# A change to a kernel

A Trainium2 kernel in raw Bass. Each change is traced through the code before it is run; then its result is given, and at the end why.

## The inputs

From the reference program:

~~~python
D_MODEL = 1024
BATCH = 1
SEQ = 512
DEPTH = 1
D_PLE = 256
HEAD_DIM = 64
ROPE_DIM = HEAD_DIM // 4
ROPE_THETA = 500000.0
N_HEADS_A = 8
N_HEADS_B = 8
WIDTH_A = N_HEADS_A * HEAD_DIM
WIDTH_B = N_HEADS_B * HEAD_DIM
N_IDX_HEADS = 8
IDX_DIM = 64
TOPK_MAX = 256
Q_BLOCK = 128
EPS = 1e-6
NEG = -1e30
SPLITS = (WIDTH_A, HEAD_DIM, HEAD_DIM, WIDTH_A,
          N_IDX_HEADS * IDX_DIM, IDX_DIM, N_IDX_HEADS,
          WIDTH_B, WIDTH_B, WIDTH_B, N_HEADS_B, WIDTH_B)
D_IN = sum(SPLITS)
DEPTH_2 = 2
GRID_W = 64
CTX_LEN = 256
D_MIX = D_MODEL
BRANCH_W = D_MIX // 2
A_HEADS = 8
A_QK = BRANCH_W // (2 * A_HEADS)
A_V = 2 * A_QK
CONV_W = 3
C_HEADS = 8
C_HEAD_DIM = BRANCH_W // C_HEADS
NA_KH = 8
NA_KW = 16
D_GROUPS = 8
D_GROUP_W = BRANCH_W // D_GROUPS
ROPE_BASE = 10000.0
N_EVEN = (DEPTH_2 + 1) // 2
N_ODD = DEPTH_2 // 2
EVEN_IN = 8 * BRANCH_W
ODD_IN = 6 * BRANCH_W
_drawn_inputs = setup_inputs
def setup_inputs(seed=0):
    out = dict(first_inputs(seed))
    for name, value in second_inputs(seed + 1).items():
        if name != "x":
            out[name + "_2"] = value
    return out
def setup_inputs(seed=0):
    import zlib
    import numpy as np
    out = dict(_drawn_inputs(seed))
    spreads = {}
    factors = {'g_post': 13.034,
     'g_ple': 17.108,
     'lam_a_2': 64.0,
     'subln_a_2': 34.301,
     'rpb_c_2': 38.17,
     'b_mod_2': 7.485,
     'norm_pre_2': 2.787,
     'norm_post_2': 3.896}
    for name, (base, spread) in spreads.items():
        noise = np.random.default_rng([zlib.crc32(name.encode()), seed]).standard_normal(out[name].shape)
        drawn = base * np.exp(spread * noise) if base else spread * noise
        out[name] = __import__('jax').numpy.asarray(drawn.astype(out[name].dtype))
    for name, factor in factors.items():
        out[name] = (out[name] * factor).astype(out[name].dtype)
    return out
~~~

## The kernel

This version passes the check below. Parts that the changes do not touch are left out, as marked.

~~~python
from contextlib import ExitStack
import numpy as np
import concourse.bass as bass
from concourse import mybir
F32 = mybir.dt.float32
F32R = mybir.dt.float32r
ALU = mybir.AluOpType
ACT = mybir.ActivationFunctionType
AX = mybir.AxisListType
P = 128
S = 512
L = 256
D = 1024
NK = D // P
ST = S // P
LT = L // P
# ... lines 17 to 24 left out
ROOM = 4
# ... lines 26 to 40 left out
WINDOW = 256
# ... lines 42 to 46 left out
UNITS = {}
_n = 0
for _name, _k in STREAM:
    UNITS[_name] = list(range(_n, _n + _k))
    _n += _k
N_UNITS = _n
GRANULES = []
# ... lines 54 to 182 left out
        self.tiles, self.keys, self.maps, self.wide = tiles, keys, maps, wide
# ... lines 184 to 192 left out
def build(nc, dram, out):
    with ExitStack() as ctx:
# ... lines 195 to 199 left out
        XH, XL = (sb(n, [P, NK, S], F32R) for n in ("x_high", "x_low"))
        CH, CL = (sb(n, [P, NK, L], F32R) for n in ("ctx_high", "ctx_low"))
# ... lines 202 to 204 left out
        BH, BL = (sb(n, [P, 4, S], F32R) for n in ("b_high", "b_low"))
# ... lines 206 to 212 left out
        TAB = sb("tables_sb", [P, 2, S])
# ... lines 214 to 220 left out
        MA = sb("merge_a", [P, NK, S])
# ... lines 222 to 228 left out
        CHA, CLA = (t[:, :, :].rearrange("p (a two) n -> p a (two n)", two=2) for t in (CH, CL))
# ... lines 230 to 238 left out
        PS = ctx.enter_context(nc.psum_tensor("psum", [P, 8 * 512], F32))
# ... lines 240 to 248 left out
        def sig(name):
            if name not in named:
                named[name] = sem(name)
            return named[name]
        def tile_in(t):
            return sig(f"x_in{t}" if t < ST else f"ctx_in{t - ST}")
        before, begun, tile_norm = {}, {}, {}
# ... lines 256 to 289 left out
        fed, ended = {"i": [], "ab": [], "n": [], "e": []}, {}
# ... lines 291 to 295 left out
        def consumed(eng, key):
            b, n = fills[key]
            eng.wait_ge(bank_free[b], n + 1)
# ... lines 299 to 312 left out
        ATT = {
# ... lines 314 to 322 left out
        def prep_of(name, pr):
            return PREPS[name] + pr
        def query_place(p):
            return QM[:, p % 4, 0, :], QM[:, p % 4, 1, :]
# ... lines 327 to 331 left out
        INDEX = [(pr, t, hh) for pr in range(HEADS // 2) for t in range(1, ST) for hh in range(2)]
# ... lines 333 to 335 left out
        EVEN = [(x, pr, t, hh) for pr in range(HEADS // 2) for x, n in ((False, LT), (True, ST))
# ... lines 337 to 356 left out
        A_QI = arena(7712, 4, S)
        A_SCW = arena(7712, 3, S)
        A_SC = arena(9760, 3, S)
# ... lines 360 to 367 left out
        ROPE_A = ([("keys", A_KF[:, 0, :], K_SWAPPED)]
                  + [(c, q[:, j, :], A_SWAPPED[:, j, :]) for c, q in (("qi", A_QI), ("qa", A_QA)) for j in range(4)])
# ... lines 370 to 382 left out
        G_CX = arena(9216, LT, D)
        G_X3N = [MA[:, 0:2, :].rearrange("p a n -> p (a n)"), arena(5120, D), TAB.rearrange("p a n -> p (a n)"),
                 MA[:, 2:4, :].rearrange("p a n -> p (a n)")]
        rows_of = lambda tiles: [tiles[:, t, :] for t in range(tiles.shape[1])]
        G_T = arena(8192, 4, S)
        E_Q = arena(0, 4, S + L)
        E_V = arena(3072, LT + ST, 512)
# ... lines 390 to 419 left out
        E_O = arena(6144, ST + LT, D)
# ... lines 421 to 423 left out
        N_V = arena(2048, ST + LT, 512)
        N_B = arena(5120, 9, WINDOW)
# ... lines 426 to 441 left out
        PAIR_BIAS = lambda h: N_B[:, 4 * (h % 2):4 * (h % 2) + 4, :].rearrange("p t n -> p (t n)")
# ... lines 443 to 445 left out
        def _(pe):
# ... lines 447 to 454 left out
            def open_two(key, b):
                open_bank(key, b)
                if count[b + 1]:
                    pe.wait_ge(bank_free[b + 1], count[b + 1])
                tied[b + 1] = (bank_free[b], count[b])
# ... lines 460 to 466 stand in the diff
                return open_bank(key, pool[0][n % len(pool[0])])
            def fills_bank(mm, key):
                mm.then_inc(bank_full[fills[key][0]], 1)
            used, tied, unit_read = [0], {}, set()
            by_k = lambda hi, lo, n: [(hi[:, k, :], lo[:, k, :]) for k in range(n)]
            X, C, B, CA = (by_k(*p) for p in ((XH, XL, NK), (CH, CL, NK), (BH, BL, 4), (CHA, CLA, 4)))
            split = lambda name: lambda k: pe.wait_ge(sig(name), k + 1)
            turned = lambda name: lambda k: consumed(pe, (name, k))
            due = []
            def tiles(chunk, k, x, c=None, part="xc"):
                units, spec = UNITS[chunk], SPEC[chunk]
                u = units[k]
                pe.wait_ge(w_hi, u + 1)
                pe.wait_ge(w_lo, u + 1)
                wh, wl = PLACE[u]
                mine = [i for i, s in enumerate(spec) if s[0][-1] in part or ("x" in part and s[0][-1] != "c")]
                gives_back = part == "xc" or u in unit_read
                unit_read.add(u)
                for i in mine:
                    kind, j, a, b = spec[i]
                    n_tiles = 2 if chunk in NARROW else len(spec)
                    key, kk = (chunk, i % n_tiles), k * len(spec) // n_tiles + i // n_tiles
                    first, last = kk == 0, kk == len(units) * len(spec) // n_tiles - 1
                    acc = next_bank(key) if first else BANK[fills[key][0]]
                    hi, lo = (c if kind.endswith("c") else x)[kk]
                    if kind == "fc":
                        one, two = slice(a, a + P), slice(a + P, b)
                        for n, (w, r) in enumerate(((wh, hi), (wh, lo), (wl, hi))):
                            pe.matmul(acc[:, 0:L], w[:, one], r, start=(first and n == 0), stop=False)
                        passes = ((wh[:, two], hi), (wh[:, two], lo), (wl[:, two], hi))
                        o = acc[:, L:2 * L]
                    elif kind == "f":
                        passes = ((wh[:, a:b], hi), (wh[:, a:b], lo), (wl[:, a:b], hi))
                        o = acc[0:b - a, :]
                    else:
                        rows = slice(P * j, P * j + P)
                        passes = ((hi[:, rows], wh[:, a:b]), (hi[:, rows], wl[:, a:b]),
                                  (lo[:, rows], wh[:, a:b]))
                        o = acc[:, 0:b - a]
                    for n, (l, r) in enumerate(passes):
                        mm = pe.matmul(o, l, r, start=(first and n == 0 and kind != "fc"),
                                       stop=(last and n == len(passes) - 1))
                    if last:
                        fills_bank(mm, key)
                        bk, n = fills[key]
                        if i == mine[-1] and gives_back:
                            unit_done[u] = (bank_full[bk], n + 1)
                    elif i == mine[-1] and gives_back:
                        used[0] += 1
                        mm.then_inc(w_used, 1)
                        unit_done[u] = (w_used, used[0])
                    yield
            def slim(chunk):
                units = UNITS[chunk]
                for part, x in enumerate((X, C)):
                    key = (chunk, part)
                    acc = open_bank(key, 6 + part)
                    for k in range(NK):
# ... lines 525 to 531 left out
                        for n, (l, r) in enumerate(((wh, hi), (wh, lo), (wl, hi))):
                            mm = pe.matmul(o, l, r, start=k == 0 and n == 0, stop=k == NK - 1 and n == 2)
                        if k == NK - 1:
# ... lines 535 to 543 left out
            def unit(chunk, k, x, c=None, part="xc"):
                for _ in tiles(chunk, k, x, c, part):
                    pass
            def stream(*chunks):
                for chunk in chunks:
                    for k in range(len(UNITS[chunk])):
                        yield from tiles(chunk, k, X)
            def feed(phase, pieces, n):
                before = set(unit_done)
                for _ in range(n):
                    next(pieces, None)
                new = set(unit_done) - before
                fed[phase].append(max(new) if new else (fed[phase] or [-1])[-1])
                for chunk, units in UNITS.items():
                    if units[-1] in new:
                        ended[chunk] = (phase, len(fed[phase]) - 1)
                while closed:
                    closed_at[closed.pop(0)] = (phase, len(fed[phase]) - 1)
            def modulate(layer, i, half):
                g = GRANULE["m", (layer, i), half]
                pe.wait_ge(raw_in[g % 2], 16 * (g // 2 + 1))
                key = (f"mod{layer}_{i}", 0)
# ... lines 566 to 595 left out
            def gemm(chunk, x, c=None, ready=None, midway=None, part="xc"):
                n = len(UNITS[chunk])
                for k in range(n):
                    if ready:
                        ready(k)
                    unit(chunk, k, x, c, part)
                    if chunk in GUEST and k in (1, 5):
                        modulate(*GUEST[chunk], int(k > 1))
                    if k == min(3, n - 2):
                        turn_due()
                    if k == 5 and midway:
                        midway()
                if chunk in GUEST and GUEST[chunk][1] < 4:
                    due.append(GUEST[chunk])
# ... lines 610 to 637 left out
            def turns(name, tiles, src, ks):
                for k in ks:
                    acc = next_bank((name, k))
                    for t in range(tiles):
                        mm = pe.transpose(acc[:, P * t:P * t + P], src[t][:, P * k:P * k + P], ident)
                    fills_bank(mm, (name, k))
            def turn_pairs(name, src, pairs=range(NK // 2)):
                for p in pairs:
                    acc = next_bank((name, p))
                    for k in range(2):
                        for t in range(LT):
# ... lines 649 to 651 left out
            def score_pair(keys, banks, prep, t, kh, kl, more=()):
                pe.wait_ge(sig("qm"), prep + 1)
                qh, ql = (q[:, P * t:P * t + P] for q in query_place(prep))
                accs = [open_bank(key, bank)[:, 0:kh.shape[-1]] for key, bank in zip(keys, banks)]
# ... lines 656 to 665 left out
            accs = [next_bank(("xT", k)) for k in range(NK)]
            for t in range(ST):
                pe.wait_ge(sig("xn"), t + 1)
                for k in range(NK):
# ... lines 670 to 672 left out
            gemm("keys", X, ready=turned("xT"))
            gemm("qi", X)
            unit("qa", 0, X)
            unit("qa", 1, X)
# ... lines 677 to 684 left out
            for k in range(2, NK):
                unit("qa", k, X)
            pe.wait_ge(sig("ki_split"), 2)
            pool[0] = UPPER
            pieces, n_pieces = stream("qb", "kb"), 2 * 4 * NK
            for first in range(0, len(INDEX), 4):
                for i in (first, first + 2):
                    pr, t, _ = INDEX[i]
                    w = P * (t + 1)
                    b = (i + 2) % 4
                    score_pair([("i", i), ("i", i + 1)], (b, b + 1), prep_of("i", pr), t,
# ... lines 696 to 700 left out
            gemm("ga", X)
            pool[0] = (5, 6, 7, 4, 2, 3)
            gemm("gb", X)
            pool[0] = (0, 1, 2, 3, 5, 6)
            gemm("vb", X)
            def score_both(s):
# ... lines 707 to 719 left out
                accs = score_pair(keys, (s % 3, (s + 1) % 3), prep_of(name, pr), t, kh, kl, more=name == "b")
# ... lines 721 to 727 left out
            def turn_both(s):
# ... lines 729 to 732 left out
                for kt in range(ATT[name].tile(i) + 1):
                    mm = pe.transpose(acc[:, P * kt:P * kt + P], A_P[:, i % 4, P * kt:P * kt + P], ident)
                fills_bank(mm, key)
            def values_both(n):
                name, d = BOTH_DUOS[n]
# ... lines 738 to 743 stand in the diff
                    for hh in range(2):
                        head = 2 * pr + hh
                        v = A_VW[:, kt, 0:64] if name == "a" else A_VB[:, kt, 64 * head:64 * head + 64]
# ... lines 747 to 754 stand in the diff
                if s >= 8 and s % 2 == 0:
                    values_both((s - 8) // 2)
                if s < len(BOTH) and s % 2 == 0:
# ... lines 758 to 763 left out
            gemm("mb0", X)
            gemm("mb1", X)
            gemm("ba0", B, ready=split("oa_lo"))
            gemm("ba1", B)
            gemm("bb0", CA, ready=split("ob_lo"))
# ... lines 769 to 773 left out
            gemm("bb1", CA, ready=turn_input)
            gemm("wo0", X, ready=split("mrg_lo"))
            by_tiles("wo1", X)
            gemm("ple0", B, ready=turned("pT"))
            gemm("ple1", B)
            def behind(name, src, turning, summing, done):
                def ready(k):
                    if k in (1, 2):
                        pool[0] = turning
                        turns(name, ST, src, range(2 * k + 2, 2 * k + 4))
                        pool[0] = summing
                    done(k)
                return ready
# ... lines 787 to 790 left out
            gemm("pg0", X, ready=behind("x1T", rows_of(M_X), (4, 5), pool[0], turned("x1T")))
            pe.wait_ge(sig("cn"), LT)
# ... lines 793 to 800 left out
            by_tiles("pg1", X, last_pair)
            def gate_rows(layer, parts=(4, 5)):
                for i in parts:
                    consumed(pe, (f"mod{layer}_{i}", 0))
# ... lines 805 to 809 left out
            pe.wait_ge(sig("cT_lo"), NK // 2)
            pool[0] = (5, 7)
            for k in range(NK):
                unit("e_q", k, X, C, "c")
            pool[0] = (4, 6)
            for k in range(4):
                unit("e_k", k, X, C, "c")
# ... lines 817 to 820 left out
            for k in range(4, NK):
                unit("e_k", k, X, C, "c")
            pool[0] = (5, 7, 1, 2)
            gemm("e_q", X, C, ready=behind("x2T", G_XN, (3, 0), pool[0], split("x2T_lo")), part="x")
            pool[0] = (3, 0, 4, 6)
            gemm("e_k", X, C, part="x")
            for k in range(NK):
                pool[0] = (5, 7, 1, 2, 4, 6)
                unit("e_v", k, X, C)
# ... lines 830 to 843 left out
            def turn_even(s, c):
# ... lines 845 to 847 left out
                for kt in range(c, min(keys_of(s) // P, c + 4)):
                    mm = pe.transpose(acc[:, P * (kt - c):P * (kt - c) + P], map_place(s, 0)[:, P * kt:P * kt + P], ident)
                fills_bank(mm, key)
            def values_even(d):
# ... lines 852 to 855 left out
                if d == 0:
                    for i in range(ST + LT):
# ... lines 858 to 860 left out
                for kt in range(n):
                    for hh in range(2):
                        head = 2 * pr + hh
                        mm = pe.matmul(acc[64 * hh:64 * hh + 64, 0:P], E_V[:, kt, 64 * head:64 * head + 64],
                                       E_PT[:, 2 * (d % 2) + hh, P * kt:P * kt + P], start=kt == 0, stop=kt == n - 1)
# ... lines 866 to 883 left out
            unit("gc", 0, X, C)
            turn_even(n - 3, 4)
            unit("gc", 1, X, C)
            turn_even(n - 2, 0)
            values_even(n // 2 - 2)
            unit("gc", 2, X, C)
            turn_even(n - 2, 4)
            unit("gc", 3, X, C)
            turn_even(n - 1, 0)
            unit("gc", 4, X, C)
            turn_even(n - 1, 4)
            for k in range(5, NK):
                unit("gc", k, X, C)
                if k == 5:
                    values_even(n // 2 - 1)
                if k >= 5:
                    for i in range(2 * (k - 5), 2 * (k - 5) + 2):
                        pe.wait_ge(sig("sq"), i + 1)
# ... lines 902 to 911 stand in the diff
                    gate_rows(0, (5,))
# ... lines 913 to 951 stand in the diff
                keys = [("n", "S", 2 * d + hh) for hh in range(2)]
                accs = [open_bank(key, 2 * (d % 2) + hh) for hh, key in enumerate(keys)]
                qh, ql = (q[:, P * t:P * t + P] for q in query_place(prep_of("n", pr)))
# ... lines 955 to 964 left out
                qm_last[prep_of("n", pr)] = keys[-1]
# ... lines 966 to 973 left out
                    mm = pe.transpose(acc[:, P * n:P * n + P], p[:, P * n:P * n + P], ident)
                fills_bank(mm, key)
            def values_near(d):
# ... lines 977 to 982 stand in the diff
                acc = open_bank(key, 5)
                for n, v in enumerate(near_values(t)):
                    for hh in range(2):
# ... lines 986 to 1002 left out
            gemm("ud", X)
            gate_rows(1)
            gemm("dft", B, ready=turned("ud"))
# ... lines 1006 to 1011 left out
            mixed = [(KH[:, k, 0:S], KL[:, k, 0:S]) for k in range(4)] + X[4:]
            gemm("oo0", mixed, ready=split("nix_lo"))
            for t in range(ST):
                rows = slice(P * t, P * t + P)
                acc = next_bank(("oo1", t))
                for k, u in enumerate(UNITS["oo1"]):
# ... lines 1018 to 1021 left out
                    for n, (l, w) in enumerate(((hi, wh), (hi, wl), (lo, wh))):
                        mm = pe.matmul(acc[:, :], l[:, rows], w, start=k == 0 and n == 0, stop=k == NK - 1 and n == 2)
# ... lines 1024 to 1027 left out
        def _(pool):
            def low_weights(first, last):
                for u in range(first, last + 1):
# ... lines 1031 to 1034 left out
                    pool.tensor_tensor(PLACE[u][1], RAW[:, g % 2, u % 4, :],
                                       PLACE[u][0].bitcast(F32), ALU.subtract).then_inc(w_lo, 1)
            def low_query(name, pr):
                p = prep_of(name, pr)
                high, out = query_place(p)
                pool.wait_ge(sig("qm_hi"), p + 1)
                pool.wait_ge(sig("qm"), p)
                pool.tensor_tensor(out, QUERIES[name][:, pr, :], high.bitcast(F32), ALU.subtract).then_inc(sig("qm"), 1)
            at = UNITS["gb"][-1] + ROOM
            low_weights(0, at - 1)
            low_query("a", 0)
            low_weights(at, UNITS["vb"][-1] + ROOM - 1)
            at = UNITS["vb"][-1] + ROOM
            for s in range(len(BOTH)):
# ... lines 1049 to 1051 left out
                if s:
                    low_weights(at, fed["ab"][s - 1] + ROOM)
                    at = max(at, fed["ab"][s - 1] + ROOM + 1)
# ... lines 1055 to 1063 left out
            last = UNITS["n_v"][-1] + ROOM - 1
            low_weights(at, UNITS["n_v"][1])
            low_query("n", 0)
            low_weights(UNITS["n_v"][2], last)
            at = last + 1
            for s in range(ATT["n"].steps):
                if s % 8 == 2 and s // 8 < 3:
                    low_query("n", s // 8 + 1)
                if s:
                    low_weights(at, fed["n"][s - 1] + ROOM)
                    at = max(at, fed["n"][s - 1] + ROOM + 1)
# ... lines 1075 to 1077 left out
        def _(sp):
# ... lines 1079 to 1137 left out
            for g in range(N_GRANULES):
# ... lines 1139 to 1166 left out
                elif g >= 2:
                    _, mod, half = GRANULES[g - 2]
# ... lines 1169 to 1181 left out
        def _(act):
            at = [0]
            def high(upto):
                while at[0] <= min(upto, N_UNITS - 1):
                    u = at[0]
                    g = granule_of(u)
                    if u % 4 == 0:
                        act.wait_ge(raw_in[g % 2], 16 * (g // 2 + 1))
                    if before_in_place[u] is not None:
                        act.wait_ge(*unit_done[before_in_place[u]])
                    act.copy(PLACE[u][0], RAW[:, g % 2, u % 4, :]).then_inc(w_hi, 1)
                    at[0] += 1
            def ahead(chunk):
                high(UNITS[chunk][-1] + ROOM - 1)
            def link(ins):
                n = act_step[0] = act_step[0] + 1
                ins.then_inc(sig("act_step"), 1)
                act.wait_ge(sig("act_step"), n)
            act_step = [0]
            def rms(name, n, src, ready, junk, c=SSQ, each=False):
                squares_summed, b = stage("squares_summed", name, n)
                for t in range(n):
                    ready(t)
# ... lines 1205 to 1224 left out
            def guest_rows(mod):
                layer, i = mod
                key = (f"mod{layer}_{i}", 0)
# ... lines 1228 to 1242 left out
            def prep(name, pr, q):
                p = prep_of(name, pr)
                if place_before(name, p) is not None:
                    filled(act, qm_last[place_before(name, p)])
                act.copy(query_place(p)[0], q).then_inc(sig("qm_hi"), 1)
# ... lines 1248 to 1256 left out
            for k in range(NK):
                if k < ROOM:
# ... lines 1259 to 1274 left out
            link(act.activation(W1, Z, ACT.Abs))
# ... lines 1276 to 1281 left out
            for hh in range(2):
                act.copy(CT[64 * hh:64 * hh + HEADS, :], A_F[0:HEADS, 1, :]).then_inc(sig("ct_hi"), 1)
            def prep_i(pr):
# ... lines 1285 to 1293 stand in the diff
                if c == "qi":
                    high(UNITS["qa"][5])
                    act.wait_ge(sig("rope_a_out"), 1)
# ... lines 1297 to 1302 left out
            def prep_b(pr):
                consumed(act, ("qb", pr))
                prep("b", pr, A_QB[:, pr, :])
            for n, i in enumerate(INDEX_SUMS):
                pr, t, hh = INDEX[i]
# ... lines 1308 to 1315 stand in the diff
                frees(act.activation(A_R[:, n % 2, 0:w], ps[:, 0:w], ACT.Relu), ("i", i))
                if ended["qb"] == ("i", n - 1):
                    for j in range(4):
                        ps = filled(act, ("qb", j))
                        frees(act.activation(A_QB[:, j, :], ps[:, :], ACT.Copy, scale=0.125), ("qb", j))
# ... lines 1321 to 1331 left out
            ahead("vb")
            for t in range(ST):
                ps = filled(act, ("vb", t))
                frees(act.copy(A_VB[:, t, :], ps[:, :]), ("vb", t))
            guest_rows(GUEST["vb"])
# ... lines 1337 to 1377 left out
            for s in range(len(BOTH) + 8):
# ... lines 1379 to 1387 left out
                if 1 <= s <= len(BOTH):
                    high(fed["ab"][s - 1] + ROOM)
# ... lines 1390 to 1394 left out
            next_unit = UNITS["mb0"][0] + ROOM
# ... lines 1396 to 1403 left out
            for j in range(NK):
# ... lines 1405 to 1462 left out
            rms("cx", LT, lambda t: G_CX[:, t, :], lambda t: act.wait_ge(sig(f"ctx_in{t}"), 16), M_JUNK, c=8)
# ... lines 1464 to 1548 left out
            def values_even(d):
                x, pr, t, _ = EVEN[2 * d]
# ... lines 1551 to 1580 left out
            high(fed["e"][2 * n - 1] + ROOM)
            turned_even(n - 3, 4)
            high(gate_units[0] + ROOM)
            turned_even(n - 2, 0)
            values_even(n // 2 - 2)
            high(gate_units[1] + ROOM)
            turned_even(n - 2, 4)
            high(gate_units[2] + ROOM)
            turned_even(n - 1, 0)
            high(gate_units[3] + ROOM)
# ... lines 1591 to 1595 left out
            high(gate_units[3] + ROOM)
            for n, i in enumerate(SIX):
                ps = filled(act, ("ms", i))
                frees(act.activation(E_RS[:, i, :], ps[:, :], ACT.Ln, bias=col("eps"), scale=1.0 / 64), ("ms", i))
                if n % 2:
                    high(gate_units[4 + n // 2] + ROOM)
# ... lines 1602 to 1607 left out
            def high_mixed(gated, his, tiles):
                for n, i in enumerate(SIX):
                    act.wait_ge(sig(gated), n + 1)
                    act.copy(his[i], tiles[i]).then_inc(sig("mix_hi"), 1)
                    if gated == "gc_g" and n % 3 == 2:
                        high(UNITS["e_ga"][1 + n // 3] + ROOM)
# ... lines 1614 to 1618 left out
            high(UNITS["e_ga"][0] + ROOM)
            high_mixed("gc_g", [BH[:, j, :] for j in range(4)] + [KH[:, 2 * p:2 * p + 2, 0:L] for p in range(2)], six_of(E_Y))
            ahead("e_ga")
            high(UNITS["eo0"][3])
            gates("e_ga", "e_ga_g", "gc_g")
            high_mixed("e_ga_g", [XH[:, j, :] for j in range(4)] + [CH[:, 2 * p:2 * p + 2, :] for p in range(2)], six_of(E_Q))
            high(UNITS["eo0"][0] + ROOM)
# ... lines 1626 to 1630 left out
            def mixed_out(c, tiles):
                for t in tiles:
# ... lines 1633 to 1639 left out
            def x3_ready(t):
# ... lines 1641 to 1643 left out
                if n < ST + LT:
# ... lines 1645 to 1655 left out
            high(UNITS["n_q"][3])
            mixed_out(0, range(ST, ST + LT))
            high(UNITS["n_q"][-1])
            act.wait_ge(sig("x3_out"), 16 * ST)
            affine_split("x3T", lambda: mixed_out(1, range(ST, ST + LT)))
            def context_out(t):
                e_ready(ST + t)
# ... lines 1663 to 1669 stand in the diff
            ahead("n_q")
            for i in range(4):
                ps = filled(act, ("n_q", i))
                frees(act.activation(N_QT[:, i, :], ps[:, :], ACT.Copy, scale=0.125), ("n_q", i))
            ahead("n_k")
            for i in range(6):
                ps = filled(act, ("n_k", i))
# ... lines 1677 to 1679 left out
            guest_rows(GUEST["n_k"])
            def prep_n(pr):
                consumed(act, ("n_q", pr))
                prep("n", pr, N_QT[:, pr, :])
            prep_n(0)
            ahead("n_v")
            for t in range(ST):
                ps = filled(act, ("n_v", t))
                frees(act.copy(N_V[:, t, :], ps[:, :]), ("n_v", t))
# ... lines 1689 to 1697 left out
            def between(n):
                t, lower = divmod(n, 2)
                of, to = (slice(0, 64), slice(64, P)) if lower else (slice(64, P), slice(0, 64))
                consumed(act, ("n_v", t + lower))
# ... lines 1702 to 1722 left out
            for s in range(steps + 6):
# ... lines 1724 to 1726 left out
                if s:
                    high(fed["n"][s - 1] + ROOM)
# ... lines 1729 to 1759 left out
                ps = filled(act, ("fmix", j))
                act.copy(N_ODD[:, j, 0:HALF - 1], ps[:, HALF + 1:S]).then_inc(sig("odd_out"), 1)
            high(UNITS["oo0"][3])
# ... lines 1763 to 1768 stand in the diff
            act.dma_start(N_QT[:, 0:2, :].rearrange("p a n -> p (a n)"), columns_of(dram["x3"], 3)).then_inc(sig("x_in3"), 16)
            high(UNITS["oo1"][-1])
            for t in range(ST):
                ps = filled(act, ("oo0", t))
                act.activation(M_JUNK[:, 0:512], ps[:, :], ACT.Square, accum_out=scr(SSQ + t)).then_inc(sig("out_squared"), 1)
                act.wait_ge(sig("out_squared"), t + 1)
            link(act.activation(scr(SSQ, ST), scr(SSQ, ST), ACT.Identity, bias=col("eps"), scale=1.0 / D))
            act.activation(scr(95), scr(95), ACT.Sqrt)
            for t in range(ST):
                ps = filled(act, ("oo1", t))
                act.activation(M_JUNK[:, 0:512], ps[:, :], ACT.Square, accum_out=scr(8 + t)).then_inc(sig("out_squared"), 1)
                act.wait_ge(sig("out_squared"), ST + t + 1)
# ... lines 1781 to 1785 left out
        def _(dve):
            dve_step = [0]
            def link(ins):
                dve_step[0] += 1
                ins.then_inc(sig("dve_step"), 1)
                dve.wait_ge(sig("dve_step"), dve_step[0])
            def root_of(name, n, t, c=SSQ):
                root_made, b = stage("root_made", name, n)
                dve.wait_ge(root_made, b + t + 1)
                link(dve.reciprocal(scr(c + t), scr(c + t)))
            def rms(name, n, c=SSQ):
                root_made, b = stage("root_made", name, 1)
                dve.wait_ge(root_made, b + 1)
                link(dve.reciprocal(scr(c, n), scr(c, n)))
# ... lines 1800 to 1804 left out
            def tile_root(name, t, c):
                dve.wait_ge(sig("tile_root"), tile_norm[name, t])
                link(dve.reciprocal(scr(c + t), scr(c + t)))
# ... lines 1808 to 1820 left out
            def low(out, x, hi, hi_name, n):
                dve.wait_ge(sig(hi_name), n)
                return dve.tensor_tensor(out, x, hi.bitcast(F32), ALU.subtract)
# ... lines 1824 to 1832 left out
            for k in range(NK):
                ps = filled(dve, ("xT", k))
                dve.wait_ge(sig("xT_hi"), k + 1)
                frees(dve.scalar_tensor_tensor(XL[:, k, :], ps[:, :], col("g_pre", k), XH[:, k, :].bitcast(F32),
                                               ALU.mult, ALU.subtract), ("xT", k))
            link(dve.memset(MX[:, :, :], 0.0))
# ... lines 1839 to 1844 left out
            link(dve.tensor_tensor(lam4[:, :, 0, :], lam4[:, :, 0, :], lam4[:, :, 1, :], ALU.mult))
            dve.tensor_reduce(scr(80, 2), lam4[:, :, 0, :], AX.X, ALU.add).then_inc(sig("lam_dot"), 1)
# ... lines 1847 to 1850 left out
            link(dve.memset(W2, 1.0))
            dve.wait_ge(sig("lam_exp"), 1)
            link(dve.tensor_tensor(scr(82), scr(81), scr(80), ALU.subtract))
            link(dve.tensor_scalar(scr(82), scr(82), -LAM_INIT, None, ALU.add))
            link(dve.tensor_scalar(scr(83), col("subln"), 1.0 - LAM_INIT, None, ALU.mult))
# ... lines 1856 to 1859 left out
            link(dve.scalar_tensor_tensor(Z, Z, 0.0, W1, ALU.min, ALU.subtract))
            dve.tensor_tensor_scan(W1, W2, Z, 0.0, ALU.mult, ALU.subtract).then_inc(sig("f_sum"), 1)
            dve.wait_ge(sig("ct_clear"), 1)
            dve.wait_ge(sig("ct_hi"), 1)
            for hh in range(2):
                dve.tensor_tensor(CT[64 * hh + 32:64 * hh + 32 + HEADS, :], W1, CT[0:HEADS, :].bitcast(F32), ALU.subtract)\
# ... lines 1866 to 1879 left out
            def rope_a(i):
# ... lines 1881 to 1883 left out
                yield
                dve.tensor_tensor(swapped, swapped, TAB[:, 1, :], ALU.mult).then_inc(sig("rope_a_part"), 1)
                yield
# ... lines 1887 to 1895 stand in the diff
                    frees(dve.tensor_scalar(A_WI, ps[:, :, 8:16], IDX_SCALE, None, ALU.mult), ("vw", 0))
                    consumed(dve, ("vw", 0))
                if i == 1:
                    for n, (k, own) in enumerate(KEY_HALVES):
# ... lines 1900 to 1912 stand in the diff
                if n % 6 == 0 and pr + 1 < HEADS // 2:
                    prep_i(pr + 1)
                consumed(dve, ("i", i))
# ... lines 1916 to 1918 left out
                else:
                    dve.wait_ge(sig("idx_sum"), summed[t] + 1)
                    ins = dve.scalar_tensor_tensor(acc, r, A_WI[:, t, h:h + 1], acc, ALU.mult, ALU.add)
# ... lines 1922 to 1940 left out
            def scale_up(layer):
                a, b = COL[f"npre{layer}"]
                link(dve.scalar_tensor_tensor(MC[:, layer, 8:16, :], MC[:, layer, 8:16, :], 1.0,
# ... lines 1944 to 1966 left out
            link(dve.tensor_scalar(A_MASK[:, 0:P], square("causal"), -1.0, None, ALU.mult))
            tiles = [(t, P * (t + 1), A_SC[:, t - 1, 0:P * (t + 1)], A_SCW[:, t - 1, 0:P * (t + 1)],
                      scr(TOP8 + 8 * (t - 1), 8)) for t in range(1, ST)]
            for t, w, sc, work, best in tiles:
                turn_of(t, dve.tensor_tensor(sc[:, P * t:w], sc[:, P * t:w], square("causal"), ALU.add))
            for n in range(TOPK // 8):
                for t, w, sc, work, best in tiles:
                    tile_ready(t)
                    turn_of(t, dve.max(best, work if n else sc))
                for t, w, sc, work, best in tiles:
# ... lines 1977 to 1982 left out
            for t, w, sc, work, best in tiles:
                tile_ready(t)
                link(dve.tensor_scalar(A_MASK[:, mask_at(t):mask_at(t) + w], work, TAKEN / 2, -NEG, ALU.is_gt, ALU.mult))
# ... lines 1986 to 2005 left out
            def max_b(i, t, m):
                ps = filled(dve, ("b", "S", i, 0))
                dve.tensor_reduce(scr(NEGMAX + i % 4), ps[:, 0:P * (t + 1)], AX.X, ALU.max, negate=True)\
# ... lines 2009 to 2170 left out
            def convolve(j, z, y, w):
                tap = lambda n: col("conv", 4 * n + j)
                link(dve.tensor_scalar(y, z, tap(1), None, ALU.mult))
                link(dve.scalar_tensor_tensor(y[:, 1:w], z[:, 0:w - 1], tap(0), y[:, 1:w], ALU.mult, ALU.add))
                dve.scalar_tensor_tensor(y[:, 0:w - 1], z[:, 1:w], tap(2), y[:, 0:w - 1], ALU.mult, ALU.add)\
                   .then_inc(sig("conv_in_read"), 1)
            def fed_even(s):
                for key, (_, f) in closed_at.items():
# ... lines 2179 to 2205 left out
            for i in SIX:
                pairs, own = ((i,), range(LT, LT + ST)) if i < 4 else ((2 * i - 8, 2 * i - 7), range(LT))
                for pr in pairs:
                    for t in own:
                        consumed(dve, ("e", "O", (LT + ST) * pr + t))
                dve.tensor_tensor(squares_of[i], values[i], values[i], ALU.mult).then_inc(sig("sq"), 1)
            def gates(chunk, name, tiles):
                for n, i in enumerate(SIX):
                    dve.wait_ge(sig(f"{name}_sig"), n + 1)
                    ps = filled(dve, (chunk, i))
                    frees(dve.tensor_tensor(tiles[i], tiles[i], ps[:, :] if i < 4 else pair(ps), ALU.mult), (chunk, i))
                for n, i in enumerate(SIX):
                    consumed(dve, (chunk, i))
                    gt = E_G[:, n, :]
                    dve.tensor_tensor(tiles[i], tiles[i], gt if i < 4 else pair(gt), ALU.mult).then_inc(sig(name), 1)
            def low_mixed(lows, his, tiles, before):
                for n, i in enumerate(SIX):
                    low(lows[i], tiles[i], his[i], "mix_hi", before + n + 1).then_inc(sig("mix_lo"), 1)
# ... lines 2224 to 2235 left out
            gates("e_ga", "e_ga_g", values)
# ... lines 2237 to 2240 left out
            link(dve.tensor_tensor(MC[:, 1, :, :], MC[:, 1, :, :], shifts, ALU.add))
            scale_up(1)
            dve.wait_ge(sig("row0"), 4)
            def x3_normed(t):
                tile_root("x3", t, 0)
                dve.tensor_scalar(G_X3N[t], E_O[:, t, :], scr(t), None, ALU.mult).then_inc(sig("x3n"), 1)
# ... lines 2247 to 2254 left out
            def add_all(name, first, n):
                x3_normed = normed_out(name, n, lambda t: E_O[:, first + t, :], "c3n" if first else "x3n",
                                       lambda t: E_O[:, first + t, :] if first else G_X3N[t], c=first)
# ... lines 2258 to 2265 left out
            affine_split("x3T", 1)
            weigh("eo_c", LT, lambda t: E_O[:, ST + t, :], lambda t: E_ROW[:, 1, :])
            rms("eo_c", LT, c=ST)
            add_all("x3_c", ST, LT)
            affine_pairs("c3T", 1)
            for i in range(6):
                ps = filled(dve, ("n_k", i))
# ... lines 2273 to 2279 stand in the diff
            def max_n(i, t):
                hh, pr = i % 2, i // (2 * ST)
                key, p = ("n", "S", i), N_P[i % 4]
# ... lines 2283 to 2287 left out
                bias = N_B[:, block:9:8 - block, :]
# ... lines 2289 to 2292 left out
            def norm_n(i, t):
                dve.wait_ge(sig("n_exp"), i + 1)
                link(dve.reciprocal(scr(RINV + i % 4), scr(ROWSUM + i % 4)))
# ... lines 2296 to 2316 left out
            for j in range(4):
                dve.wait_ge(sig("gn_sig"), j + 1)
                link(dve.tensor_tensor(N_G[:, j, :], N_G[:, j, :], MA[:, j, :], ALU.mult))
# ... lines 2320 to 2330 left out
            for j in range(4):
# ... lines 2332 to 2336 left out
                frees(dve.tensor_tensor(whole[:, HALF + 1:S], even[:, HALF - 1:0:-1], odd[:, HALF - 2::-1], ALU.subtract),
# ... lines 2338 to 2347 left out
            for t in range(ST):
                ps = filled(dve, ("oo0", t))
                dve.wait_ge(sig("out_squared"), t + 1)
                link(dve.tensor_tensor(N_O[:, t, 0:512], ps[:, :], N_ROW[:, 0:512], ALU.mult))
# ... lines 2352 to 2358 stand in the diff
                link(dve.reciprocal(scr(8 + t), scr(8 + t)))
                for part in (slice(0, 512), slice(512, D)):
                    dve.scalar_tensor_tensor(N_O[:, t, part], N_O[:, t, part], scr(8 + t), x[:, part], ALU.mult, ALU.add)\
# ... lines 2362 to 2375 left out
~~~

## The check

Each version is built for the chip and then run in the instruction-level simulator with its race detector on. The run must end, and the outputs must be finite and agree with the reference within bounds. A version can fail by a data race, a semaphore race, a deadlock, NaN or inf, wrong values, a read of memory that it has not written, or a refusal by the build. The simulator fills memory that was never written with NaN and refuses most reads of bytes that still belong to an earlier tile.

## Change 1, to the kernel above

~~~diff
--- before.py
+++ after.py
@@ -460,7 +460,7 @@
                 return PS[:, 512 * b:512 * b + 1024]
             ALL, LOWER, UPPER, LAST = tuple(range(8)), tuple(range(4)), tuple(range(4, 8)), (6, 7)
             APART_E = (0, 1, 2, 3, 6, 7)
-            GATED, MEANS = (0, 1, 6, 2, 3, 7), (4, 5)
+            MEANS, GATED = (3, 7), (4, 5, 0, 1, 6, 2)
             pool = [ALL]
             def next_bank(key):
                 n = turn[pool[0]] = turn.get(pool[0], -1) + 1
@@ -738,6 +738,9 @@
                 pr, t = ATT[name].duos[d]
                 for hh in range(2):
                     consumed(pe, (name, "T", 2 * d + hh, 0))
+                if (name, d) == ("b", 0):
+                    for kt in range(ST):
+                        consumed(pe, ("vb", kt))
                 key = (name, "O", d)
                 acc = open_bank(key, 5)
                 for kt in range(t + 1):
@@ -747,8 +750,6 @@
                         mm = pe.matmul(acc[64 * hh:64 * hh + 64, 0:P], v,
                                        A_PT[:, 2 * (d % 2) + hh, P * kt:P * kt + P], start=kt == 0, stop=kt == t)
                 fills_bank(mm, key)
-            for t in range(ST):
-                consumed(pe, ("vb", t))
             pool[0] = LAST
             pieces = stream(*NARROW)
             for s in range(len(BOTH) + 7):
@@ -902,10 +903,13 @@
                         key = ("ms", SIX[i])
                         acc = open_bank(key, 4 + i % 2)
                         fills_bank(pe.matmul(acc[:, :], square("ones_blk"), E_SQ[:, SIX[i], :], start=True, stop=True), key)
+            pool[0] = GATED
+            for _ in zip(tiles("e_ga", 0, X, C), tiles("e_ga", 1, X, C)):
+                pass
             pool[0] = MEANS
             gate_rows(0, (4,))
             pool[0] = GATED
-            for k in range(NK):
+            for k in range(2, NK):
                 unit("e_ga", k, X, C)
                 if k == 4:
                     pool[0] = MEANS
@@ -913,39 +917,37 @@
                     pool[0] = GATED
             mixed = [(BH[:, k, :], BL[:, k, :]) for k in range(4)] + X[:4]
             mixed_c = [(KH[:, k, 0:L], KL[:, k, 0:L]) for k in range(4)] + C[:4]
-            pool[0] = (4, 5, 0, 1, 3)
+            pool[0] = (3, 7, 4, 5, 6)
             gemm("eo0", mixed, mixed_c, ready=lambda k: pe.wait_ge(sig("mix_lo"), 3 * (k // 2) + 3), part="x")
-            pool[0] = (6, 2, 7, 3, 0)
+            pool[0] = (0, 1, 2, 6, 4)
             by_tiles("eo1", mixed, gives_back=False)
-            pool[0] = (4, 5)
+            pool[0] = (3, 7)
             for k in range(NK):
                 unit("eo0", k, mixed, mixed_c, "c")
-            pool[0] = (1, 0)
+            pool[0] = (5, 4)
             for k in range(4):
                 unit("eo1", k, mixed, mixed_c, "c")
             pe.wait_ge(sig("x3n"), ST)
-            pool[0] = (6, 2, 7, 3)
+            pool[0] = (0, 1, 2, 6)
             turns("x3T", ST, G_X3N, range(4))
-            pool[0] = (1, 0)
+            pool[0] = (5, 4)
             for k in range(4, NK):
                 unit("eo1", k, mixed, mixed_c, "c")
             def turn_context():
                 pe.wait_ge(sig("c3n"), LT)
-                pool[0] = (1, 0, 7, 3)
+                pool[0] = (5, 4, 2, 6)
                 turn_pairs("c3T", E_O[:, ST:, :])
-                pool[0] = (4, 5, 6, 2)
-            pool[0] = (4, 5, 6, 2)
-            gemm("n_q", X, ready=behind("x3T", G_X3N, (7, 3), pool[0], split("x3T_lo")), midway=turn_context)
+                pool[0] = (3, 7, 0, 1)
+            pool[0] = (3, 7, 0, 1)
+            gemm("n_q", X, ready=behind("x3T", G_X3N, (2, 6), pool[0], split("x3T_lo")), midway=turn_context)
             pe.wait_ge(sig("c3T_lo"), NK // 2)
-            pool[0] = (1, 0, 7, 3, 4, 5, 6)
+            pool[0] = (5, 4, 2, 6, 3, 7, 0)
             gemm("n_k", X, C)
-            pool[0] = (2, 1, 0, 7, 3, 4)
+            pool[0] = (1, 5, 4, 2, 6, 3)
             gemm("n_v", X, C)
             pool[0] = ALL
             for i in range(6):
                 consumed(pe, ("n_k", i))
-            for i in range(ST + LT):
-                consumed(pe, ("n_v", i))
             def score_near(d):
                 pr, t = ATT["n"].duos[d]
                 pe.wait_ge(sig("qm"), prep_of("n", pr) + 1)
@@ -977,6 +979,9 @@
                 pr, t = ATT["n"].duos[d]
                 for hh in range(2):
                     consumed(pe, ("n", "T", 2 * d + hh))
+                if d == 0:
+                    for i in range(ST + LT):
+                        consumed(pe, ("n_v", i))
                 if d == 1:
                     pe.wait_ge(sig("v_between"), 6)
                 key = ("n", "O", d)
@@ -1285,9 +1290,10 @@
                 act.wait_ge(sig("rope_a_out"), 2 + pr)
                 prep("i", pr, A_QI[:, pr, :])
             for c, q, scale in (("qi", A_QI, 1.0), ("qa", A_QA, -0.125)):
+                if c == "qa":
+                    high(UNITS["qb"][0])
+                    prep_i(0)
                 ahead(c)
-                if c == "qa":
-                    prep_i(0)
                 for j in range(4):
                     ps = filled(act, (c, j))
                     frees(act.activation(q[:, j, :], ps[:, :], ACT.Copy, scale=scale), (c, j))
@@ -1308,8 +1314,8 @@
                 w = P * (t + 1)
                 if n % 6 == 0 and pr + 1 < HEADS // 2:
                     prep_i(pr + 1)
-                if n:
-                    high(fed["i"][n - 1] + ROOM)
+                if n >= 3:
+                    high(fed["i"][n - 3] + ROOM)
                 ps = filled(act, ("i", i))
                 if n >= 2:
                     act.wait_ge(sig("idx_sum"), n - 1)
@@ -1663,7 +1669,9 @@
             def context_summed(t):
                 act.wait_ge(sig("x3"), ST + t + 1)
             rms("eo_c", LT, lambda t: E_O[:, ST + t, :], context_out, M_JUNK, c=ST)
+            high(UNITS["n_k"][1])
             rms("x3_c", LT, lambda t: E_O[:, ST + t, :], context_summed, M_JUNK, c=ST, each=True)
+            high(UNITS["n_k"][3])
             affine_pairs("c3T")
             for h in range(2):
                 act.dma_start(PAIR_BIAS(h), dram["bias"][h]).then_inc(sig(f"bias_in{h}"), 16)
@@ -1763,6 +1771,8 @@
             for j in range(4):
                 act.wait_ge(sig("fmix_g"), j + 1)
                 act.copy(XH[:, 4 + j, :], N_Y[:, j, :]).then_inc(sig("nix_hi"), 1)
+                if j:
+                    high(UNITS["oo0"][3 + j])
             act.wait_ge(sig("nix_lo"), 8)
             for t in range(3):
                 act.dma_start(N_X[:, t, :], columns_of(dram["x3"], t)).then_inc(sig(f"x_in{t}"), 16)
@@ -1887,9 +1897,16 @@
                 dve.wait_ge(sig("rope_a_part"), 2 * i + 2)
                 dve.tensor_tensor(q, q, swapped, ALU.add).then_inc(sig("rope_a_out"), 1)
                 yield
+            def prep_i(pr):
+                p = prep_of("i", pr)
+                high, out = query_place(p)
+                dve.wait_ge(sig("qm_hi"), p + 1)
+                dve.tensor_tensor(out, A_QI[:, pr, :], high.bitcast(F32), ALU.subtract).then_inc(sig("qm"), 1)
             for i in range(5):
                 for _ in rope_a(i):
                     pass
+                if i == 3:
+                    prep_i(0)
                 if i == 0:
                     ps = filled(dve, ("vw", 0)).rearrange("p (t n) -> p t n", t=ST)
                     link(dve.tensor_copy(A_VW[:, :, 0:64], ps[:, :, 16:80]))
@@ -1900,13 +1917,7 @@
                         for m, rows in enumerate((own, half_of(1) if own == half_of(0) else half_of(0))):
                             low(BL[rows, k, :], A_KF[own, 0, :], BH[own, k, :], "ki_hi", 2 * n + m + 1)\
                                 .then_inc(sig("ki_split"), 1)
-            def prep_i(pr):
-                p = prep_of("i", pr)
-                high, out = query_place(p)
-                dve.wait_ge(sig("qm_hi"), p + 1)
-                dve.tensor_tensor(out, A_QI[:, pr, :], high.bitcast(F32), ALU.subtract).then_inc(sig("qm"), 1)
             summed, query_ropes = {}, (part for i in range(5, 9) for part in rope_a(i))
-            prep_i(0)
             for n, i in enumerate(INDEX_SUMS):
                 pr, t, hh = INDEX[i]
                 h, w = 2 * pr + hh, P * (t + 1)
@@ -2273,7 +2284,7 @@
                 p = slice(2 * (i - 4), 2 * (i - 4) + 2)
                 part = (slice(None), i, slice(0, S)) if i < 4 else (slice(None), p, slice(S, S + L))
                 frees(low(KL[part], ps if i < 4 else pair(ps), KH[part], "nk_hi", i + 1), ("n_k", i))
-            dve.memset(N_B[:, 8, :], 0.0)
+            link(dve.memset(N_B[:, 8, :], 0.0))
             for t in range(LT):
                 ps = filled(dve, ("n_v", ST + t))
                 frees(dve.tensor_copy(N_V[:, ST + t, :], ps[:, :]), ("n_v", ST + t))
@@ -2352,7 +2363,6 @@
             for t in range(ST):
                 x = N_X[:, t, :] if t < 3 else N_QT[:, 0:2, :].rearrange("p a n -> p (a n)")
                 ps = filled(dve, ("oo1", t))
-                dve.wait_ge(sig("out_squared"), ST + t + 1)
                 link(dve.tensor_tensor(N_O[:, t, 512:], ps[:, :], N_ROW[:, 512:], ALU.mult))
                 dve.wait_ge(sig(f"x_in{t}"), 64)
                 dve.wait_ge(sig("out_root"), t + 1)
~~~

### Trace

1. Inventory, in diff order.
- MEANS and GATED swap banks: (4,5) becomes (3,7), and (0,1,6,2,3,7) becomes (4,5,0,1,6,2).
- The PE wait for `("vb", t)` moves into `values_both`, under `(name, d) == ("b", 0)`.
- `e_ga` units 0 and 1 are interleaved with `zip` before `gate_rows(0, (4,))`, and the loop now starts at 2.
- Pools for eo0, eo1, x3T, c3T, n_q, n_k and n_v are renumbered.
- The PE wait for `n_v` moves into `values_near`, d == 0.
- ACT: `high(qb[0])` and `prep_i(0)` come before `ahead("qa")`. The index loop uses `fed["i"][n - 3]`. Extra `high` calls appear for n_k[1], n_k[3] and oo0[3+j].
- DVE: `prep_i(0)` runs after rope 3, and the memset of N_B gets a link.
- DVE: `out_squared >= ST + t + 1` is removed before the read of the `oo1` bank.

2. Bank renumbering. Mapping old to new over eo0, (4,5,0,1,3) to (3,7,4,5,6), gives 4→3, 5→7, 0→4, 1→5, 3→6. From eo1, (6,2,7,3,0) to (0,1,2,6,4), come 6→0, 2→1, 7→2. Checked on n_v: (2,1,0,7,3,4) maps to (1,5,4,2,6,3), as printed. GATED maps to (4,5,0,1,6,2), as printed. It is one consistent permutation. Meetings with the fixed banks go through `open_bank`, whose body is mostly left out; `open_two` shows the same form of wait, on `bank_free` at `count`.

3. Does the zip lose work or miscount? Each generator has six tiles. For k=0, `first` holds for all six, so `next_bank` opens 4,5,0,1,6,2 once each. Tile i of unit 1 follows tile i of unit 0, so `fills[key]` exists. The code after the last yield is empty, so stopping generator 1 without exhausting it loses nothing. `used[0]` rises for unit 0 and then unit 1, in issue order. Banks 4 and 5 last held the `ms` sums, which ACT releases with its Ln and `frees`. In that loop ACT calls `high(gate_units[4 + n // 2] + ROOM)`, at most gate_units[6]+4. If gate_units begins with the gc units, as its pairing with gc 0..3 suggests, that covers e_ga[0..2] and needs only gc work already issued. No cycle appears.

4. `vb` and `n_v` waits. The readers are the matmuls using `A_VB` (only name "b") and `near_values` (N_V). The new waits stand before the first matmul of duo 0 in each, and PE issues later duos behind them. Score matmuls read keys and queries: `score_near` is preceded by `consumed(pe, ("n_k", i))` and waits on `qm`. The first b duo being d=0 rests on BOTH_DUOS, whose definition is left out.

5. `prep_i(0)`. ACT waits `rope_a_out >= 2`, meaning key and query tile 0 are roped, then copies and raises `qm_hi`. DVE, after rope 3, waits `qm_hi >= 1` and subtracts. Could ACT block on DVE here? Rope 3 needs qi copies, which ACT issued in the preceding loop pass. `high(qb[0])` needs an older unit, about qa[4], released by PE. PE's printed qa units do not wait on `qm`, though lines 677-684 are left out. The DVE definition now precedes its first call, and the `qm_hi` wait also covers the DVE's own read-after-write through ACT's wait.

6. Index loop lag. There are 64 pieces over 24 scores, four tiles per unit: about two units per three steps. Before n=3, `ahead("qa")` covers qa[-1]+3. At a later step ACT has supplied fed[n-3]+4. PE needs at most about fed[n-1]+1 before score n, and fed grows by about 2 in that span. The supply suffices by this estimate; the exact feed calls are left out.

7. n_k highs. If a place turns over after four units, n_k[1] needs n_q[5]. In `gemm`, `midway()` follows `unit(5)`, so the `c3n` wait comes after that release. n_k[3] needs n_q[7], behind `c3n`; ACT has by then issued the roots through `rms("x3_c", ...)`, and DVE can finish. For oo0[4..6], units 0..2 need `nix_lo` 1..3, belonging to the KH half. Their DVE lines are left out, so nothing is claimed against them.

8. Memset link. It adds a completion wait on DVE's own step, and nothing external can hold it.

9. The removed wait. ACT does:
`ps = filled(act, ("oo1", t))`
`act.activation(M_JUNK[:, 0:512], ps[:, :], ACT.Square, accum_out=scr(8 + t)).then_inc(sig("out_squared"), 1)`.
DVE now does:
`ps = filled(dve, ("oo1", t))`
`link(dve.tensor_tensor(N_O[:, t, 512:], ps[:, :], N_ROW[:, 512:], ALU.mult))`.
Both read all 128 partitions of one whole bank. Does another wait separate them? DVE's `out_squared >= t + 1` in the oo0 loop reaches only 4, while ACT's oo1 squares bring the count to 5..8. `filled` gives both engines the same release when PE fills the bank.

10. Trips. At t=0 DVE has passed `out_squared >= 4`, which ACT itself also reached before starting oo1, after a link and a Sqrt. When bank_full rises both may start. At t=1 DVE has waited `out_root >= 1`, which concerns tile 0 only; ACT then does Square on tile 1 while DVE may multiply tile 1. At t=3 the same holds. The waits `x_in{t}` and `out_root >= t + 1` stand after the PSUM read. The `out_root` wait still protects `scr(8 + t)`, so values have an order, but the bank accesses do not.

11. Are two reads harmless? The Trainium skill's PSUM page says they are not: ScalarE reading together with VectorE on one bank and quadrant raises PSUM_COLLISION and can return wrong data, reads against reads included. The kept neighbours, `dve.wait_ge(sig("out_squared"), t + 1)` for oo0 and `xT_hi` for xT, separate exactly this pair of readers.

12. Weighing. The other hunks close on the printed lines or rest on unseen ones without a visible contradiction. The one concrete fault is the unordered ACT and DVE access to each oo1 bank, open in all four trips. The forecast is a PSUM bank conflict reported as a data race near the end. The remaining doubt is whether the detector counts two reads.

Verdict before the run: it fails with a data race (chance of passing: 24 in 100).

### Result

The version failed with a data race.

~~~text
PsumBankConflict: PSUM bank conflict (core 0): Activation READ(psum) and the earlier DVE READ(psum) both use PSUM bank 6, partitions 0-31, and nothing orders them: the earlier instruction is DVE instruction #1230 and engine Activation is only synchronized with DVE instructions through #1225.
Prior Instruction I-15620 : DVE TensorTensor wait:S[bank_full6]>=47 out=[dt.float32@arena_set+8704:[[13072, 128], [1, 512]]] in=[dt.float32@psum_set+3072:[[4096, 128], [1, 512]], dt.float32@gate_rows_set+512:[[1024, 128], [1, 512]]] op=AluOpType.mult  update:S[dve_step]++1
Current Instruction I-12836 : ACT Activation wait:S[bank_full6]>=47 out=[dt.float32r@q_masked_set:[[4096, 128], [1, 512]], dt.float32@small_set+8:[[96, 128], [1, 1]]] in=[dt.float32@psum_set+3072:[[4096, 128], [1, 512]], 0, 1, 0] func=ActivationFunctionType.Square  update:S[out_squared]++1
~~~

## Trying a fix

Step 9 found this fault. The message's bank 6 holds an oo1 tile: DVE #1230 is the TensorTensor into N_O times the gate rows, I-12836 is ACT's Square into M_JUNK, and both wait only for bank_full6 >= 47. ACT knows DVE through #1225 alone. The repair restores the out_squared wait.

~~~diff
--- before.py
+++ after.py
@@ -2364,4 +2364,5 @@
                 x = N_X[:, t, :] if t < 3 else N_QT[:, 0:2, :].rearrange("p a n -> p (a n)")
                 ps = filled(dve, ("oo1", t))
+                dve.wait_ge(sig("out_squared"), ST + t + 1)
                 link(dve.tensor_tensor(N_O[:, t, 512:], ps[:, :], N_ROW[:, 512:], ALU.mult))
                 dve.wait_ge(sig(f"x_in{t}"), 64)
~~~

With the wait back, DVE reads each oo1 bank only after ACT's Square of tile t has raised out_squared to ST + t + 1, as in the version that passed. ACT's Square needs only the filled bank, so no cycle appears. The conflict lay near the end of the kernel, so most other hunks probably ran clean before it; a fault seen only in the final values could still show. Chance of passing: 88 in 100.

The patched version passed the check.

The run confirms the restored wait: the bank conflict is gone and the whole check passes, though the patched version was not run on a chip. The patch cures the fault. It gives up the change's removal of that wait, and with it any overlap of the two reads of a tile. The forecast's "needs only the filled bank" holds for the printed lines; lines 1781 to 1785 are left out. The other hunks passed together, and none was tested alone.

## Why change 1 failed

The Trainium skill's PSUM page gives the rule that decides the case: ScalarE and VectorE must not access one bank × quadrant at once, reads included. Before the change, `dve.wait_ge(sig("out_squared"), ST + t + 1)` kept it, since the increment rides on the Square itself. That page measured `PSUM_COLLISION` and wrong read data when such accesses overlap. On a chip an overlap of these two reads could therefore raise that error and return wrong data; this was not run.

The trace in hindsight. The verdict was right. Step 9 decided it, by setting the two readers of one bank side by side, and step 11 supplied the rule on reads. The result settles the doubt left in step 12: the detector does count two reads. The message names only t=0, by `small_set+8`, which is `scr(8 + t)` there. Steps 10 and 12 call the other three trips open too, but that rests on where ACT raises `out_root`, likely in the left-out lines 1781 to 1785. If it is raised only after all four Squares, DVE's `out_root` wait at t=0 already orders the later trips, so the claim for them is unconfirmed. Step 3's six tiles and gate_units order, step 4's first b duo, step 5's "about qa[4]", step 6's supply estimate and step 7's four-unit turnover rested on left-out lines or guesses. The patched version keeps those hunks and passed, so together they did no harm in the simulator.

To carry over. When a change drops a semaphore wait in front of a VectorE read of PSUM, look for any access by ScalarE or TensorE to the same bank and quadrant that the wait kept apart, such as a ScalarE read released by the same fill. Two reads by different engines in one bank and quadrant need an order too, and a wait that the reading engine takes only after its PSUM read does not put that read behind the other access.
